# A change to a kernel

A Trainium2 kernel in Tile. Each change is traced through the code before it is run; then its result is given, and at the end why.

## The inputs

From the reference program:

~~~python
D_MODEL = 1024
BATCH = 1
SEQ = 512
DEPTH = 2
HEAD_DIM = 64
N_HEADS_MOBA = 4
N_HEADS_FOX = 4
N_HEADS_MLA = 4
N_HEADS_DIL = 4
W_MOBA = N_HEADS_MOBA * HEAD_DIM
W_FOX = N_HEADS_FOX * HEAD_DIM
W_DIL = N_HEADS_DIL * HEAD_DIM
MOBA_BLOCK = 256
MOBA_TOPK = 3
MOBA_Q_CHUNK = 64
Q_BLOCK = 128
MLA_Q_RANK = 192
MLA_KV_RANK = 128
MLA_NOPE_DIM = 64
MLA_ROPE_DIM = 32
MLA_V_DIM = 64
MLA_Q_UP = N_HEADS_MLA * (MLA_NOPE_DIM + MLA_ROPE_DIM)
MLA_KV_UP = N_HEADS_MLA * (MLA_NOPE_DIM + MLA_V_DIM)
W_MLA = N_HEADS_MLA * MLA_V_DIM
DILATED_CONFIGS = ((128, 1), (512, 4), (2048, 16))
ROPE_THETA = 10000.0
RMS_EPS = 1e-6
D_FF = -(-8 * D_MODEL // (3 * 256)) * 256
IN_SIZES = (3 * W_MOBA, 3 * W_FOX, N_HEADS_FOX, MLA_Q_RANK, MLA_KV_RANK, MLA_ROPE_DIM, 3 * W_DIL)
D_IN = 3 * W_MOBA + 3 * W_FOX + N_HEADS_FOX + MLA_Q_RANK + MLA_KV_RANK + MLA_ROPE_DIM + 3 * W_DIL
MIX_WIDTH = W_MOBA + W_FOX + W_MLA + W_DIL
kernel_name = "hybrid_parallel_heads_decoder"
def setup_inputs(seed: int = 0) -> dict:
    key = jax.random.key(seed)
    ks = jax.random.split(key, 16)
    f32 = jnp.float32
    def nrm(k, shape, fan_in):
        return jax.random.normal(k, shape, f32) * (fan_in ** -0.5)
    def gain(k, dim):
        return 1.0 + 0.02 * jax.random.normal(k, (DEPTH, dim), f32)
    x = jax.random.normal(ks[0], (BATCH, SEQ, D_MODEL), f32)
    positions = jnp.broadcast_to(jnp.arange(SEQ, dtype=jnp.int32)[None, :], (BATCH, SEQ))
    return {
        "x": x,
        "positions": positions,
        "w_in": nrm(ks[1], (DEPTH, D_MODEL, D_IN), D_MODEL),
        "b_forget": 0.1 * jax.random.normal(ks[2], (DEPTH, N_HEADS_FOX), f32),
        "g_mla_q": gain(ks[3], MLA_Q_RANK),
        "w_mla_q_up": nrm(ks[4], (DEPTH, MLA_Q_RANK, MLA_Q_UP), MLA_Q_RANK),
        "g_mla_kv": gain(ks[5], MLA_KV_RANK),
        "w_mla_kv_up": nrm(ks[6], (DEPTH, MLA_KV_RANK, MLA_KV_UP), MLA_KV_RANK),
        "w_out": nrm(ks[7], (DEPTH, MIX_WIDTH, D_MODEL), MIX_WIDTH),
        "g_pre_mix": gain(ks[8], D_MODEL),
        "g_post_mix": gain(ks[9], D_MODEL),
        "w_gate": nrm(ks[10], (DEPTH, D_MODEL, D_FF), D_MODEL),
        "w_up": nrm(ks[11], (DEPTH, D_MODEL, D_FF), D_MODEL),
        "w_down": nrm(ks[12], (DEPTH, D_FF, D_MODEL), D_FF),
        "g_pre_ffn": gain(ks[13], D_MODEL),
        "g_post_ffn": gain(ks[14], D_MODEL),
    }
def setup_inputs(seed=0):
    import zlib
    import numpy as np
    out = dict(_drawn_inputs(seed))
    spreads = {}
    factors = {'g_mla_q': 8.0, 'g_mla_kv': 7.451, 'g_post_ffn': 3.47, 'b_forget': 6.057}
    for name, (base, spread) in spreads.items():
        noise = np.random.default_rng([zlib.crc32(name.encode()), seed]).standard_normal(out[name].shape)
        drawn = base * np.exp(spread * noise) if base else spread * noise
        out[name] = __import__('jax').numpy.asarray(drawn.astype(out[name].dtype))
    for name, factor in factors.items():
        out[name] = (out[name] * factor).astype(out[name].dtype)
    return out
~~~

## The kernel

This version passes the check below.

~~~python
import math
import numpy as np
import concourse.bass as bass
import concourse.tile as tile
from concourse import mybir
from concourse._compat import with_exitstack
F32 = mybir.dt.float32
F32R = mybir.dt.float32r
I32 = mybir.dt.int32
AF = mybir.ActivationFunctionType
ALU = mybir.AluOpType
PSUM = bass.MemoryType.PSUM
P = 128
S = 512
NT = S // P
D = 1024
KD = D // P
FF = 2816
KF = FF // P
EPS = 1e-6
NEG = -1e30
C_MOBA, C_FOX, C_LAT, C_DIL = 0, 768, 1536, 1892
N_LAT = 356
NR, NTMP, NPART, WRAW, WSPL = 12, 5, 4, 5, 6
PRW = P * NT * (NT + 1) // 2
SHARE_MIX, SHARE_HEADS, SHARE_FFN = 4, 10, 2
L_CQ, L_CKV, L_KR = 4, 196, 324
K_ID, K_TRI, K_CAUSAL, K_DIL, K_SGN, K_FQ, K_FR = 0, 128, 256, 768, 1280, 1281, 1282
K_ALL = K_FR + 16
def _constants():
    c = np.zeros((P, K_ALL), np.float32)
    p = np.arange(P)
    c[:, K_ID:K_ID + P] = np.eye(P)
    c[:, K_TRI:K_TRI + P] = p[:, None] <= p[None, :]
    d = p[:, None] - np.arange(S)[None, :] + (S - P)
    c[:, K_CAUSAL:K_CAUSAL + S] = np.where(d >= 0, 0.0, NEG)
    m = (d <= 128).astype(int) + (d % 4 == 0) + (d % 16 == 0)
    c[:, K_DIL:K_DIL + S] = np.where((d >= 0) & (m > 0), np.log(np.maximum(m, 1)), NEG)
    c[:, K_SGN] = np.where(p % 64 < 32, -1.0, 1.0)
    c[:, K_FQ] = (10000.0 ** (-(p % 32) / 32.0)).astype(np.float32)
    c[:, K_FR:K_FR + 16] = (10000.0 ** (-np.arange(16) / 16.0)).astype(np.float32)
    return c
def _two_pi_parts():
    parts, rest = [], 2.0 * math.pi
    for _ in range(3):
        e = math.floor(math.log2(rest)) - 7
        v = math.floor(rest / 2.0 ** e) * 2.0 ** e
        parts.append(v)
        rest -= v
    parts.append(float(np.float32(rest)))
    return parts
def f32(ap):
    return ap.bitcast(F32)
@with_exitstack
def decoder(ctx, tc, x, positions, w_in, b_forget, g_mla_q, w_mla_q_up, g_mla_kv, w_mla_kv_up,
            w_out, g_pre_mix, g_post_mix, w_gate, w_up, w_down, g_pre_ffn, g_post_ffn, consts, out):
    nc = tc.nc
    depth = w_in.shape[0]
    keep = ctx.enter_context(tc.tile_pool(name="keep", bufs=1))
    wp = ctx.enter_context(tc.tile_pool(name="wp", bufs=1))
    small = ctx.enter_context(tc.tile_pool(name="small", bufs=8))
    ps_mm = ctx.enter_context(tc.tile_pool(name="ps_mm", bufs=3, space=PSUM))
    ps_s = ctx.enter_context(tc.tile_pool(name="ps_s", bufs=2, space=PSUM))
    ps_t = ctx.enter_context(tc.tile_pool(name="ps_t", bufs=2, space=PSUM))
    ps_o = ctx.enter_context(tc.tile_pool(name="ps_o", bufs=1, space=PSUM))
    def bank(pool, name):
        return pool.tile([P, 512], F32, name=name, tag=pool.name)
    scratch = ctx.enter_context(tc.tile_pool(name="scratch", bufs=1, space=bass.MemoryType.DRAM))
    x_mid = [scratch.tile([S, D], F32, name=f"x_mid{l}") for l in range(depth - 1)]
    def R(dt, name):
        return keep.tile([P, 512], dt, name=name, tag="ring", bufs=NR)
    def T(dt, name):
        return keep.tile([P, 512], dt, name=name, tag="temp", bufs=NTMP)
    def H(name):
        return keep.tile([P, 512], F32, name=name, tag="part", bufs=NPART)
    def slot(tag, dt, name):
        n = 6 if tag == "E" else 4
        return keep.tile([P, n, 512], dt, name=name, tag="slot" + tag)[:, 0:4, :]
    def load_x(l, t):
        xt = [R(F32, "xt") for _ in range(2)]
        src = x[0] if l == 0 else x_mid[l - 1]
        for c in range(2):
            nc.sync.dma_start(xt[c], src[t * P:(t + 1) * P, 512 * c:512 * c + 512])
        return xt
    cst = keep.tile([P, K_ALL], F32, name="cst")
    x0 = load_x(0, 0)
    nc.scalar.dma_start(cst[:, K_ID:K_TRI], consts[:, K_ID:K_TRI])
    ident = cst[:, K_ID:K_ID + P]
    tri = cst[:, K_TRI:K_TRI + P]
    ones = keep.tile([P, P], F32, name="ones")
    nc.vector.memset(ones, 1.0)
    warm = small.tile([P, 1], F32, name="warm", tag="warm", bufs=1)
    nc.scalar.activation(warm, ones[:, 0:1], AF.Square)
    mhalf = keep.tile([P, 2], F32, name="mhalf")
    nc.vector.memset(mhalf, -0.5)
    cosT = keep.tile([P, S], F32, name="cosT")
    sinT = keep.tile([P, S], F32, name="sinT")
    cosN = keep.tile([P, NT, 16], F32, name="cosN")
    sinN = keep.tile([P, NT, 16], F32, name="sinN")
    ptb = [keep.tile([P, 512], F32R, name=f"ptb{i}") for i in range(2)]
    for z in ptb:
        nc.vector.memset(f32(z[:, 0:P]), 0.0)
    def gain(src, l, queue=nc.scalar):
        g = [R(F32, "gain") for _ in range(2)]
        for c in range(2):
            queue.dma_start(g[c], src[l:l + 1, 512 * c:512 * c + 512].broadcast_to([P, 512]))
        return g
    chunk_no = [0]
    pool_share = [SHARE_MIX]
    def weights(src, shape, into=None):
        raw = wp.tile([P] + shape, F32, name="wraw", tag="wraw", bufs=WRAW)
        if into is None:
            hi = wp.tile([P] + shape, F32R, name="whi", tag="whi", bufs=WSPL)
            lo = wp.tile([P] + shape, F32R, name="wlo", tag="wlo", bufs=WSPL)
        else:
            hi, lo = into
        nc.sync.dma_start(raw, src)
        nc.scalar.copy(hi, raw)
        chunk_no[0] += 1
        if pool_share[0] and chunk_no[0] % pool_share[0] == 0:
            nc.gpsimd.tensor_tensor(lo, raw, f32(hi), op=ALU.subtract)
        else:
            nc.vector.tensor_tensor(lo, raw, f32(hi), op=ALU.subtract)
        return hi, lo
    def weights_twice(src, shape):
        raw = wp.tile([P] + shape, F32, name="wraw", tag="wraw", bufs=WRAW)
        hi = wp.tile([P] + shape, F32R, name="whi", tag="whi", bufs=WSPL)
        lo = wp.tile([P] + shape, F32R, name="wlo", tag="wlo", bufs=WSPL)
        for i in range(2):
            nc.sync.dma_start(raw[64 * i:64 * i + 64], src)
        nc.scalar.copy(hi, raw)
        nc.vector.tensor_tensor(lo[0:64], raw[0:64], f32(hi[0:64]), op=ALU.subtract)
        return hi, lo
    def w_cols(l, c0, n, k0, kn):
        return w_in[l, k0 * P:(k0 + kn) * P, c0:c0 + n].rearrange("(k p) c -> p k c", p=P)
    def weights_v(l, c0, i):
        return weights(w_cols(l, c0, 256, 2 * i, 2), [2, 256])
    last_mm = [None]
    def mm3(ps, a_hi, a_lo, b_hi, b_lo, start, stop):
        nc.tensor.matmul(ps, a_hi, b_hi, start=start, stop=False)
        nc.tensor.matmul(ps, a_hi, b_lo, start=False, stop=False)
        last_mm[0] = nc.tensor.matmul(ps, a_lo, b_hi, start=False, stop=stop)
    def pre_norm(t, xt, g, h):
        hn, r = norm_stats(xt)
        norm_scale(xt, g, hn, r)
        return norm_turn(t, norm_transpose(hn), h)
    def norm_stats(xt):
        ss = small.tile([P, 2], F32, name="ss", tag="ss")
        hn = [T(F32, "hn") for _ in range(2)]
        for j in range(2):
            square_mean(hn[j], xt[j], ss[:, j:j + 1])
        return hn, row_rstd(ss)
    def norm_scale(xt, g, hn, r):
        for j in range(2):
            nc.vector.scalar_tensor_tensor(hn[j], xt[j], r, g[j], op0=ALU.mult, op1=ALU.mult)
        return hn
    def norm_transpose(hn):
        pts = []
        for j in range(2):
            pt = bank(ps_t, "hnT")
            for k in range(4):
                nc.tensor.transpose(pt[:, k * P:(k + 1) * P], hn[j][:, k * P:(k + 1) * P], ident)
            pts.append(pt)
        return pts
    def norm_turn(t, pts, h):
        for j in range(2):
            v = pts[j].rearrange("p (k t) -> p k t", k=4)
            hi, lo = [h[i][j][:, :, t * P:(t + 1) * P] for i in range(2)]
            last = nc.scalar.copy(hi, v), nc.vector.tensor_tensor(lo, v, f32(hi), op=ALU.subtract)
        return last
    def square_mean(junk, src, ss):
        nc.scalar.activation(junk, src, AF.Square, scale=D ** -0.5, accum_out=ss)
    def row_rstd(ss):
        r = small.tile([P, 1], F32, name="rstd", tag="rstd")
        nc.gpsimd.tensor_scalar(r, ss[:, 0:1], ss[:, 1:2], EPS, op0=ALU.add, op1=ALU.add)
        nc.gpsimd.tensor_tensor(r, r, mhalf[:, 0:1], op=ALU.pow)
        return r
    def rope_tables():
        pos = T(F32, "pos")
        posn = small.tile([P, NT], F32, name="posn", tag="posn", bufs=1)
        posi = T(I32, "posi")
        posni = small.tile([P, NT], I32, name="posni", tag="posni", bufs=1)
        nc.scalar.dma_start(posi, positions[0:1, :].broadcast_to([P, S]))
        nc.scalar.dma_start(posni, positions.rearrange("o (t p) -> p (o t)", p=P))
        nc.vector.tensor_copy(pos, posi)
        nc.vector.tensor_copy(posn, posni)
        nc.vector.tensor_scalar(pos, pos, cst[:, K_FQ:K_FQ + 1], None, op0=ALU.mult)
        angn = small.tile([P, NT * 16], F32, name="angn", tag="angn", bufs=1)
        for t in range(NT):
            nc.vector.tensor_scalar(angn[:, 16 * t:16 * (t + 1)], cst[:, K_FR:K_FR + 16], posn[:, t:t + 1], None, op0=ALU.mult)
        kn = small.tile([P, NT * 16], F32, name="kn", tag="kn", bufs=1)
        magic = 1.5 * 2.0 ** 23
        pi = 3.1415925
        for ang, k, ct, st in ((angn, kn, cosN.rearrange("p t j -> p (t j)"), sinN.rearrange("p t j -> p (t j)")),
                               (pos, f32(posi), cosT, sinT)):
            nc.vector.tensor_scalar(k, ang, 1.0 / (2.0 * math.pi), magic, op0=ALU.mult, op1=ALU.add)
            nc.vector.tensor_scalar(k, k, magic, None, op0=ALU.subtract)
            for c in _two_pi_parts():
                nc.vector.scalar_tensor_tensor(ang, k, -c, ang, op0=ALU.mult, op1=ALU.add)
            nc.vector.tensor_scalar(ang, ang, pi, -pi, op0=ALU.min, op1=ALU.max)
            nc.vector.tensor_scalar(k, ang, -1.0, None, op0=ALU.mult)
            nc.vector.tensor_tensor(k, k, ang, op=ALU.max)
            nc.vector.tensor_scalar(k, k, -1.0, math.pi / 2.0, op0=ALU.mult, op1=ALU.add)
            nc.scalar.activation(ct, k, AF.Sin)
            nc.scalar.activation(st, ang, AF.Sin)
        nc.vector.tensor_scalar(sinT, sinT, cst[:, K_SGN:K_SGN + 1], None, op0=ALU.mult)
    def mixing(l, h_in, in_slots, out_slots, w_first):
        def hh(k, ts=slice(0, S)):
            return h_in[0][k // 4][:, k % 4, ts]
        def hl(k, ts=slice(0, S)):
            return h_in[1][k // 4][:, k % 4, ts]
        mix = {}
        def proj_v(c0, tag):
            w = []
            vt = new_v(tag)
            def fetch():
                w.extend(w_first if w_first and c0 == C_FOX + 512 else [weights_v(l, c0, i) for i in range(4)])
            def step(t):
                ps = bank(ps_mm, "ps_v")
                ts = slice(t * P, (t + 1) * P)
                for k in range(KD):
                    hi, lo = w[k // 2]
                    mm3(ps[:, 0:256], hh(k, ts), hl(k, ts), hi[:, k % 2, :], lo[:, k % 2, :], k == 0, k == KD - 1)
                    yield 0.33
                put_v(vt, t, ps[:, 0:256].rearrange("p (a b d) -> p a b d", a=2, b=2))
            return vt, [(None if t else fetch, lambda t=t: step(t), 2.6) for t in range(NT)]
        def new_v(tag):
            return slot(tag, F32R, "v").rearrange("p t (c d) -> p t c d", d=64)
        def put_v(vt, t, src):
            v = vt[:, t].rearrange("p (a c) d -> p a c d", a=2)
            hi, lo = v[:, :, 0:4:3, :], v[:, :, 1:3, :]
            nc.scalar.copy(hi, src)
            nc.vector.tensor_tensor(lo, src, f32(hi), op=ALU.subtract)
        def fetch_T(c0):
            return [weights(w_cols(l, c0, P, 4 * i, 4), [4, P]) for i in range(2)]
        def proj_T(w):
            ps = bank(ps_mm, "ps_qk")
            for i in range(2):
                hi, lo = w[i]
                for j in range(4):
                    k = 4 * i + j
                    mm3(ps, hi[:, j, :], lo[:, j, :], hh(k), hl(k), k == 0, k == KD - 1)
                    yield 0.65
            return ps
        def rope(ps, scale):
            a = T(F32, "rope_a")
            b = T(F32, "rope_b")
            nc.scalar.mul(a, ps, scale)
            for i in range(4):
                o = i ^ 1
                nc.sync.dma_start(b[32 * o:32 * o + 32, :], a[32 * i:32 * i + 32, :])
            nc.vector.tensor_tensor(a, a, cosT, op=ALU.mult)
            nc.gpsimd.tensor_tensor(b, b, sinT, op=ALU.mult)
            nc.vector.tensor_tensor(a, a, b, op=ALU.add)
            return a
        def q_pair(src, scale):
            r = []
            for i in range(2):
                q = R(F32R, "q_stk")
                own, oth = slice(64 * i, 64 * i + 64), slice(64 - 64 * i, 128 - 64 * i)
                nc.scalar.mul(q[own], src[own], scale)
                nc.vector.scalar_tensor_tensor(q[oth], src[own], scale, f32(q[own]), op0=ALU.mult, op1=ALU.subtract)
                r.append(q)
            return r
        def k_pair(src):
            r = []
            kl = R(F32R, "kl_stk")
            for i in range(2):
                kh = R(F32R, "kh_stk")
                own, oth = slice(64 * i, 64 * i + 64), slice(64 - 64 * i, 128 - 64 * i)
                nc.scalar.copy(kh[own], src[own])
                nc.scalar.copy(kh[oth], src[own])
                nc.vector.tensor_tensor(kl[own], src[own], f32(kh[own]), op=ALU.subtract)
                r.append((kh, kl[own]))
            return r
        def proj_qk(c0, rotary):
            passes = {}
            q = {}
            w = {}
            def fetch(j):
                w[j] = fetch_T(c0 + P * (2 * (j % 2) + j // 2))
            def step_q(i):
                ps = yield from proj_T(w[2 * i])
                q[i] = q_pair(rope(ps, 0.125), 1.0) if rotary else q_pair(ps, 0.125)
            def step_k(i):
                ps = yield from proj_T(w[2 * i + 1])
                for j, (kh, kl) in enumerate(k_pair(rope(ps, 1.0) if rotary else ps)):
                    passes[2 * i + j] = [(q[i][j], kh), (q[i][j][64 * j:64 * j + 64], kl)]
            return passes, [(lambda j=j: fetch(j), lambda j=j: (step_k if j % 2 else step_q)(j // 2), 5.2) for j in range(4)]
        units_done = [0]
        half_mix = {}
        def attention(e0, tag, passes, vt, bias, spans, outer):
            units = [(h, sp) for sp in spans for h in range(4)] if outer else [(h, sp) for h in range(4) for sp in spans]
            return [(attend(e0, tag, h, sp[0], sp[1], passes, vt, bias), sum(sp) * (sp[1] - sp[0]) + sp[1], lambda h=h: h in passes)
                    for h, sp in units]
        def run(steps):
            for fetch, go, _ in steps:
                if fetch:
                    fetch()
                for _ in go():
                    pass
        def weave(parts):
            steps = [st for _, fill in parts for st in fill]
            def stream():
                for fetch, go, _ in steps:
                    if fetch:
                        fetch()
                    yield from go()
            work = stream()
            owed = [0.0]
            def spend(cost):
                owed[0] += cost
                while owed[0] > 0:
                    got = next(work, None)
                    if got is None:
                        owed[0] = 0.0
                        return
                    owed[0] -= got
            plan = []
            for units, fill in parts:
                rate = sum(f[2] for f in fill) / sum(u[1] for u in units)
                plan += [(gen, rate * weight, ready) for gen, weight, ready in units]
            def begin(i):
                while not plan[i][2]():
                    owed[0] -= next(work)
                next(plan[i][0])
            begin(0)
            for i, (gen, cost, _) in enumerate(plan):
                if i + 1 < len(plan):
                    begin(i + 1)
                for _ in gen:
                    spend(cost / 2)
            spend(1e9)
        def attend(e0, tag, h, qa, qb, passes, vt, bias):
            neg = small.tile([P, NT], F32, name="neg", tag="neg", bufs=3)
            e = e0 + h // 2
            nq = qb - qa
            den = small.tile([P, nq], F32, name="den", tag="den", bufs=4)
            pr = keep.tile([P, PRW], F32, name="pr", tag="pr", bufs=2)
            offs = {}
            off = 0
            for qt in range(qa, qb):
                nk = (qt + 1) * P
                ps = bank(ps_s, "ps_s")
                w = max(256, nk)
                n = len(passes[h])
                for i, (a, b) in enumerate(passes[h]):
                    nc.tensor.matmul(ps[:, 0:w], a[:, qt * P:(qt + 1) * P], b[:, 0:w], start=i == 0, stop=i == n - 1)
                p = pr[:, off:off + nk]
                nc.vector.tensor_tensor_reduce(p, ps[:, 0:nk], bias(h, qt, p), scale=-1.0, scalar=3e38,
                                               op0=ALU.add, op1=ALU.min, accum_out=neg[:, qt:qt + 1])
                nc.scalar.activation(p, p, AF.Exp, bias=neg[:, qt:qt + 1], scale=-1.0, accum_out=den[:, qt - qa:qt - qa + 1])
                offs[qt] = off
                off += nk
            nc.vector.reciprocal(den, den)
            for qt in range(qa, qb):
                p = pr[:, offs[qt]:offs[qt] + (qt + 1) * P]
                nc.gpsimd.tensor_scalar(p, p, den[:, qt - qa:qt - qa + 1], 1.0, op0=ALU.mult, op1=ALU.mult)
            yield
            ncol = (qb - qa) * P
            po = bank(ps_o, "ps_o")
            ops = {}
            def turn(blocks, hi, lo):
                pt = bank(ps_t, "pT")
                for i, (kt, qt) in enumerate(blocks):
                    nc.tensor.transpose(pt[:, i * P:(i + 1) * P], pr[:, offs[qt] + kt * P:offs[qt] + (kt + 1) * P], ident)
                n = len(blocks) * P
                nc.scalar.copy(hi, pt[:, 0:n])
                nc.vector.tensor_tensor(lo, pt[:, 0:n], f32(hi), op=ALU.subtract)
            def weigh(kt):
                mh, ml, o = ops[kt]
                v = vt[:, kt, 2 * h:2 * h + 2, :].rearrange("p a d -> p (a d)")
                nc.tensor.matmul(o, v, mh, start=kt == 0, stop=False)
                nc.tensor.matmul(o, v, ml, start=False, stop=kt == qb - 1)
            def turn_last():
                hi, lo = ptb
                turn([(qb - 1, qb - 1), (qb - 2, qb - 2), (qb - 2, qb - 1)], hi[:, P:512], lo[:, P:512])
                o = po[:, ncol - 256:ncol]
                ops[qb - 1] = (hi[:, 0:256], lo[:, 0:256], o)
                ops[qb - 2] = (hi[:, 256:512], lo[:, 256:512], o)
            units_done[0] += 1
            bufs = [[pta[:, 2 * j + i, :] for i in range(2)] for j in range(2)]
            if nq == 4:
                for kt in (0, 1):
                    n = (4 - kt) * P
                    hi, lo = [z[:, 0:n] for z in bufs[kt]]
                    turn([(kt, qt) for qt in range(kt, 4)], hi, lo)
                    ops[kt] = (hi, lo, po[:, kt * P:512])
            elif qa > 0:
                hi, lo = bufs[units_done[0] % 2]
                turn([(kt, qt) for kt in (0, 1) for qt in (qa, qa + 1)], hi, lo)
                for kt in (0, 1):
                    ops[kt] = (hi[:, 256 * kt:256 * kt + 256], lo[:, 256 * kt:256 * kt + 256], po[:, 0:ncol])
            if nq == 2:
                turn_last()
            yield
            if nq == 4:
                turn_last()
            if qb > 2:
                weigh(0)
                weigh(1)
                yield
            for kt in range(qb - 2, qb):
                weigh(kt)
            cols = slice(qa * P, qb * P)
            own, oth = slice(64 * (h % 2), 64 * (h % 2) + 64), slice(64 - 64 * (h % 2), 128 - 64 * (h % 2))
            if h % 2 == 0:
                half_mix[e, qa] = (H("mixf"), H("mixt"))
            mf, mt = half_mix[e, qa]
            nc.scalar.copy(mt[own, 0:ncol], po[oth, 0:ncol])
            nc.vector.tensor_tensor(mf[own, 0:ncol], po[own, 0:ncol], mt[own, 0:ncol], op=ALU.add)
            if h % 2 == 1:
                if e0 not in mix:
                    m = slot(tag, F32R, "mix")
                    for i in range(2):
                        mix[e0 + i] = (m[:, 2 * i, :], m[:, 2 * i + 1, :])
                mh, ml = mix[e]
                nc.scalar.copy(mh[:, cols], mf[:, 0:ncol])
                nc.gpsimd.tensor_tensor(ml[:, cols], mf[:, 0:ncol], f32(mh[:, cols]), op=ALU.subtract)
        def window(col):
            return lambda h, qt, tmp: cst[:, col + (NT - 1 - qt) * P:col + S]
        vt_fox, steps = proj_v(C_FOX + 512, out_slots[0])
        latq = slot(out_slots[3], F32, "lat")
        lat = [latq[:, t, :] for t in range(NT)]
        steps[0][0]()
        lat_hi = keep.tile([P, KD, N_LAT], F32R, name="lat_hi", tag="slotE")
        lat_lo = [slot(s, F32R, "lat_lo") for s in out_slots[1:3]]
        wl = [weights(w_in[l, k * P:(k + 1) * P, C_LAT:C_LAT + N_LAT], [N_LAT],
                      into=(lat_hi[:, k, :], lat_lo[k // 4][:, k % 4, 0:N_LAT])) for k in range(KD)]
        for t in range(NT):
            for _ in steps[t][1]():
                pass
            ps = bank(ps_mm, "ps_lat")
            ts = slice(t * P, (t + 1) * P)
            for k in range(KD):
                mm3(ps[:, 0:N_LAT], hh(k, ts), hl(k, ts), *wl[k], k == 0, k == KD - 1)
            nc.scalar.copy(lat[t][:, 0:N_LAT], ps[:, 0:N_LAT])
        fox_passes, fox_qk = proj_qk(C_FOX, False)
        run(fox_qk[:1])
        if l == 0:
            with tc.issue_after(normed[0].ins):
                nc.scalar.dma_start(cst[:, K_TRI:], consts[:, K_TRI:])
        bf = small.tile([P, 4], F32, name="bf", tag="bf", bufs=1)
        nc.sync.dma_start(bf, b_forget[l:l + 1, :].broadcast_to([P, 4]))
        fg = small.tile([P, NT, 4], F32, name="fg", tag="fg", bufs=1)
        ab = small.tile([P, NT, 4], F32, name="ab", tag="fab", bufs=1)
        ex = small.tile([P, NT, 4], F32, name="ex", tag="fex", bufs=1)
        up = small.tile([P, NT, 4], F32, name="up", tag="fup", bufs=1)
        for t in range(NT):
            nc.vector.tensor_tensor(fg[:, t, :], lat[t][:, 0:4], bf, op=ALU.add)
        nc.vector.tensor_scalar(ab, fg, -1.0, None, op0=ALU.mult)
        nc.vector.tensor_tensor(ab, ab, fg, op=ALU.min)
        nc.scalar.activation(ex, ab, AF.Exp)
        nc.vector.tensor_scalar(up, ex, 1.0, None, op0=ALU.add)
        nc.vector.tensor_scalar(ab, up, -1.0, None, op0=ALU.add)
        nc.vector.tensor_tensor(ex, ex, ab, op=ALU.subtract)
        nc.scalar.activation(ab, up, AF.Ln)
        nc.vector.reciprocal(up, up)
        nc.vector.tensor_tensor(ex, ex, up, op=ALU.mult)
        nc.vector.tensor_tensor(ab, ab, ex, op=ALU.add)
        nc.vector.tensor_scalar(fg, fg, 0.0, None, op0=ALU.min)
        nc.vector.tensor_tensor(fg, fg, ab, op=ALU.subtract)
        ncb = {}
        def fox_bias(h, qt, tmp):
            if h not in ncb:
                ncb[h] = T(F32, "ncb")
                nc.sync.dma_start(ncb[h].rearrange("p (t q) -> p t q", q=P),
                                  ncd.rearrange("(t h) q -> h t q", h=4)[h:h + 1].broadcast_to([P, NT, P]))
            nk = (qt + 1) * P
            nc.vector.scalar_tensor_tensor(tmp, ncb[h][:, 0:nk], cum[:, qt, h:h + 1], window(K_CAUSAL)(h, qt, tmp),
                                           op0=ALU.add, op1=ALU.add)
            return tmp
        if l == 0:
            with tc.issue_after(normed[0].ins), tc.issue_after(normed[1].ins):
                rope_tables()
        gq = keep.tile([P, 192], F32, name="gq", tag="gq", bufs=1)
        gkv = keep.tile([P, P], F32, name="gkv", tag="gkv", bufs=1)
        nc.sync.dma_start(gq, g_mla_q[l:l + 1, :].broadcast_to([P, 192]))
        nc.sync.dma_start(gkv, g_mla_kv[l:l + 1, :].broadcast_to([P, P]))
        jk = T(F32, "jk")
        pq0, pq1 = bank(ps_t, "cq0T"), bank(ps_t, "cq1T")
        pkv = bank(ps_s, "ckvT")
        for t in range(NT):
            ss = small.tile([P, 2], F32, name="ss2", tag="ss2")
            zq, zkv = lat[t][:, L_CQ:L_CKV], lat[t][:, L_CKV:L_KR]
            nc.scalar.activation(jk[:, 0:192], zq, AF.Square, accum_out=ss[:, 0:1])
            nc.scalar.activation(jk[:, 192:320], zkv, AF.Square, accum_out=ss[:, 1:2])
            r = small.tile([P, 2], F32, name="r2", tag="r2")
            nc.gpsimd.tensor_scalar(r[:, 0:1], ss[:, 0:1], 1.0 / 192, EPS, op0=ALU.mult, op1=ALU.add)
            nc.gpsimd.tensor_scalar(r[:, 1:2], ss[:, 1:2], 1.0 / 128, EPS, op0=ALU.mult, op1=ALU.add)
            nc.gpsimd.tensor_tensor(r, r, mhalf, op=ALU.pow)
            nc.vector.scalar_tensor_tensor(zq, zq, r[:, 0:1], gq, op0=ALU.mult, op1=ALU.mult)
            nc.vector.scalar_tensor_tensor(zkv, zkv, r[:, 1:2], gkv, op0=ALU.mult, op1=ALU.mult)
            ts = slice(t * P, (t + 1) * P)
            nc.tensor.transpose(pq0[:, ts], lat[t][:, L_CQ:L_CQ + P], ident)
            nc.tensor.transpose(pq1[0:64, ts], lat[t][:, L_CQ + P:L_CKV], ident)
            nc.tensor.transpose(pkv[:, ts], zkv, ident)
        def split(src, rows=P):
            hi, lo = R(F32R, "sp_hi"), R(F32R, "sp_lo")
            nc.scalar.copy(hi[0:rows], src)
            nc.vector.tensor_tensor(lo[0:rows], src, f32(hi[0:rows]), op=ALU.subtract)
            return hi[0:rows], lo[0:rows]
        q0, kvT = split(pq0), split(pkv)
        q1 = R(F32R, "q1_stk")
        nc.scalar.copy(q1[0:64], pq1[0:64])
        nc.vector.tensor_tensor(q1[64:128], pq1[0:64], f32(q1[0:64]), op=ALU.subtract)
        run(fox_qk[1:2])
        wq0 = weights(w_mla_q_up[l, 0:P, :], [384])
        wq1 = weights_twice(w_mla_q_up[l, P:192, :], [384])
        wkv = weights(w_mla_kv_up[l], [512])
        nat = keep.tile([P, 8, 4, 96], F32, name="nat", tag="slotE")
        qn = [nat[:, t] for t in range(NT)]
        kn = [nat[:, NT + t] for t in range(NT)]
        vt_mla = new_v(out_slots[1])
        def rope_nat(x1, x2, c, s, o1, o2, t1):
            nc.vector.tensor_tensor(o1, x1, c, op=ALU.mult)
            nc.vector.tensor_tensor(t1, x2, s, op=ALU.mult)
            nc.vector.tensor_tensor(o1, o1, t1, op=ALU.subtract)
            nc.vector.tensor_tensor(o2, x2, c, op=ALU.mult)
            nc.vector.tensor_tensor(t1, x1, s, op=ALU.mult)
            nc.vector.tensor_tensor(o2, o2, t1, op=ALU.add)
        rk = small.tile([P, NT, 32], F32, name="rk", tag="rk", bufs=1)
        t4 = small.tile([P, NT, 16], F32, name="t4", tag="t4", bufs=1)
        kr = latq[:, :, L_KR:N_LAT]
        rope_nat(kr[:, :, 0:16], kr[:, :, 16:32], cosN, sinN, rk[:, :, 0:16], rk[:, :, 16:32], t4)
        for t in range(NT):
            ts = slice(t * P, (t + 1) * P)
            ps = bank(ps_mm, "ps_qup")
            mm3(ps[:, 0:384], q0[0][:, ts], q0[1][:, ts], wq0[0], wq0[1], True, False)
            nc.tensor.matmul(ps[:, 0:384], q1[:, ts], wq1[0], start=False, stop=False)
            nc.tensor.matmul(ps[:, 0:384], q1[0:64, ts], wq1[1][0:64], start=False, stop=True)
            qr = small.tile([P, 4, 32], F32, name="qr", tag="qr", bufs=2)
            t1 = small.tile([P, 4, 16], F32, name="t1", tag="t1", bufs=2)
            pv = ps[:, 0:384].rearrange("p (h d) -> p h d", h=4)
            nc.scalar.mul(qn[t][:, :, 0:64], pv[:, :, 0:64], 96.0 ** -0.5)
            nc.scalar.mul(qr, pv[:, :, 64:96], 96.0 ** -0.5)
            rope_nat(qr[:, :, 0:16], qr[:, :, 16:32], cosN[:, t, None, :].to_broadcast([P, 4, 16]),
                     sinN[:, t, None, :].to_broadcast([P, 4, 16]), qn[t][:, :, 64:80], qn[t][:, :, 80:96], t1)
            ps = bank(ps_mm, "ps_kvup")
            mm3(ps, kvT[0][:, ts], kvT[1][:, ts], wkv[0], wkv[1], True, True)
            kv = ps.rearrange("p (h c d) -> p h c d", h=4, c=2)
            nc.scalar.copy(kn[t][:, :, 0:64], kv[:, :, 0, :])
            put_v(vt_mla, t, ps.rearrange("p (a b c d) -> p a b c d", a=2, b=2, c=2)[:, :, :, 1, :])
            nc.vector.tensor_copy(kn[t][:, :, 64:96], rk[:, t, None, :].to_broadcast([P, 4, 32]))
        pta = slot(out_slots[3], F32R, "pta")
        mla_passes = {}
        def mla_head(h):
            qk = []
            for src in (qn, kn):
                pt = bank(ps_t, "natT")
                for t in range(NT):
                    nc.tensor.transpose(pt[0:96, t * P:(t + 1) * P], src[t][:, h, :], ident)
                qk.append(split(pt[0:96], 96))
            (qh, ql), (kh, kl) = qk
            mla_passes[h] = [(qh, kh), (ql, kh), (qh, kl)]
            yield 0.9
        heads = [(None, lambda h=h: mla_head(h), 0.9) for h in range(4)]
        vt_moba, v_moba = proj_v(C_MOBA + 512, out_slots[2])
        moba_passes, moba_qk = proj_qk(C_MOBA, True)
        dil_passes, dil_qk = proj_qk(C_DIL, True)
        psc = bank(ps_s, "ps_cum")
        fgs = fg.rearrange("p t h -> p (t h)")
        for u in range(NT):
            nc.tensor.matmul(psc[:, 4 * u:16], ones if u else tri, fgs[:, 0:16 - 4 * u], start=u == 0, stop=u == NT - 1)
        cum = small.tile([P, NT, 4], F32, name="cum", tag="cum", bufs=1)
        ncum = small.tile([P, NT, 4], F32, name="ncum", tag="ncum", bufs=1)
        pv = psc[:, 0:16].rearrange("p (t h) -> p t h", h=4)
        nc.vector.tensor_copy(cum, pv)
        nc.vector.tensor_scalar(ncum, pv, -1.0, None, op0=ALU.mult)
        ncd = scratch.tile([NT * 4, P], F32, name="ncd", tag="ncd", bufs=2)
        nc.sync.dma_start(ncd.rearrange("c p -> p c"), ncum.rearrange("p t h -> p (t h)"))
        run(heads[:1])
        vt_dil, v_dil = proj_v(C_DIL + 512, "E")
        causal = window(K_CAUSAL)
        early, late = [2, 3, 4, 5, 0, 1], [6, 7]
        wo = {}
        xt = []
        gains = []
        h2 = []
        park = {}
        def fetch_early(c):
            room = [None] * len(early)
            if c == 0:
                q = [slot(out_slots[i], F32R, "wearly") for i in (0, 1)]
                room = [(a[:, 2 * i, :], a[:, 2 * i + 1, :]) for a in q for i in range(2)] + [None] * 2
            for e, into in zip(early, room):
                wo[e, c] = weights(w_out[l, e * P:(e + 1) * P, 512 * c:512 * c + 512], [512], into=into)
        def fetch_late(c):
            q = slot(in_slots[1 + 2 * c], F32R, "wlate")
            for i, e in enumerate(late):
                wo[e, c] = weights(w_out[l, e * P:(e + 1) * P, 512 * c:512 * c + 512], [512],
                                   into=(q[:, 2 * i, :], q[:, 2 * i + 1, :]))
        def project(t, c, es):
            ts = slice(t * P, (t + 1) * P)
            ps = bank(ps_mm, "ps_out")
            for i, e in enumerate(es):
                mm3(ps, mix[e][0][:, ts], mix[e][1][:, ts], *wo[e, c], i == 0, i == len(es) - 1)
                yield 0.65
            return ps
        def parked(t, c):
            if c == 0:
                if not park:
                    park["q"] = slot(in_slots[2], F32, "park")
                park[t, c] = park["q"][:, t, :]
            else:
                park[t, c] = keep.tile([P, PRW], F32, name="park", tag="pr", bufs=2)[:, 0:512]
            return park[t, c]
        def step_first(t, c, es):
            ps = yield from project(t, c, es)
            nc.scalar.copy(parked(t, c), ps)
        def close(t, ys):
            ss = small.tile([P, 2], F32, name="ssp", tag="ssp")
            for c in range(2):
                jk = T(F32, "jk2")
                square_mean(jk, ys[c], ss[:, c:c + 1])
                nc.vector.tensor_tensor(park[t, c], ys[c], gains[0][c], op=ALU.mult)
            r = row_rstd(ss)
            for c in range(2):
                nc.vector.scalar_tensor_tensor(xt[t][c], park[t, c], r, xt[t][c], op0=ALU.mult, op1=ALU.add)
            hn, r = norm_stats(xt[t])
            norm_scale(xt[t], gains[1], hn, r)
            def turn(behind):
                with tc.issue_after(behind.ins):
                    norm_turn(t, norm_transpose(hn), h2)
            turns.append(turn)
        turns = []
        def prepare():
            gains.extend([gain(g_post_mix, l), gain(g_pre_ffn, l)])
            xt.extend(load_x(l, t) for t in range(NT))
            h2.extend(new_h(out_slots))
            fetch_early(1)
        def step_last(t):
            ps = yield from project(t, 1, early + late)
            parked(t, 1)
            close(t, [park[t, 0], ps])
        def step_close(t):
            for c in range(2):
                ps = yield from project(t, c, late)
                nc.vector.tensor_tensor(park[t, c], ps, park[t, c], op=ALU.add)
            close(t, [park[t, 0], park[t, 1]])
        def fetch_first():
            fetch_late(0)
            fetch_late(1)
        fox = attention(2, "M0", fox_passes, vt_fox, fox_bias, [(0, NT)], False)
        mla = attention(4, "M1", mla_passes, vt_mla, causal, [(0, NT)], False)
        moba = attention(0, "M2", moba_passes, vt_moba, causal, [(0, NT)], False)
        dil = attention(6, in_slots[0], dil_passes, vt_dil, window(K_DIL), [(0, 2), (2, 4)], True)
        pool_share[0] = SHARE_HEADS
        weave([(fox, fox_qk[2:] + v_moba + heads[1:]),
               (mla, moba_qk[:2] + v_dil),
               (moba, moba_qk[2:] + dil_qk[:1] + [(lambda: fetch_early(0), lambda: iter(()), 0)] + dil_qk[1:]),
               (dil[0:4], [(fetch_first, lambda: step_first(2, 0, early), 3.9), (None, lambda: step_first(3, 0, early), 3.9)]),
               (dil[4:8], [(None, lambda: step_first(0, 0, early + late), 5.2), (None, lambda: step_first(1, 0, early + late), 5.2),
                           (prepare, lambda: step_last(0), 5.2), (None, lambda: step_last(1), 5.2),
                           (None, lambda: step_first(2, 1, early), 5.1)])])
        run([(None, lambda: step_first(3, 1, early), 0)])
        turns[0](last_mm[0])
        run([(None, lambda: step_close(2), 0)])
        turns[1](last_mm[0])
        run([(None, lambda: step_close(3), 0)])
        return xt, h2, turns[2:]
    def ffn(l, xt, h, turns, f_slots, after):
        fq = []
        for tag in f_slots + ["M0", "M1"]:
            q = slot(tag, F32, "f")
            fq += [q[:, i, :] for i in range(4)]
        def w_of(src, j, into=(None, None)):
            cs = slice(j * P, (j + 1) * P)
            return [weights(src[l, 4 * i * P:4 * (i + 1) * P, cs].rearrange("(k p) c -> p k c", p=P), [4, P], into=into[i])
                    for i in range(2)]
        def block(ps, w, hs):
            for k in range(KD):
                hi, lo = w[k // 4]
                mm3(ps[:, hs], hi[:, k % 4, :], lo[:, k % 4, :], h[0][k // 4][:, k % 4, hs], h[1][k // 4][:, k % 4, hs],
                    k == 0, k == KD - 1)
        pool_share[0] = SHARE_FFN
        room = keep.tile([P, 6, 512], F32R, name="w_half", tag="slotE")
        room = [room[:, i, :].rearrange("p (k c) -> p k c", c=P) for i in range(4)]
        halves = [(bank(ps_mm, "ps_g"), w_of(w_gate, 0)), (bank(ps_mm, "ps_u"), w_of(w_up, 0)),
                  (bank(ps_mm, "ps_g"), w_of(w_gate, 1)), (bank(ps_o, "ps_u"), w_of(w_up, 1, (room[0:2], room[2:4])))]
        for hs in (slice(0, 256), slice(256, 512)):
            for i, (ps, w) in enumerate(halves):
                block(ps, w, hs)
                if i % 2 == 1 and turns:
                    turns.pop(0)(last_mm[0])
        pool_share[0] = 0
        for j in range(KF):
            if j < 2:
                (pg, _), (pu, _) = halves[2 * j:2 * j + 2]
            else:
                wg, pg = w_of(w_gate, j), bank(ps_mm, "ps_g")
                block(pg, wg, slice(0, 512))
                wu, pu = w_of(w_up, j), bank(ps_mm, "ps_u")
                block(pu, wu, slice(0, 512))
            f = fq[j]
            nc.scalar.activation(f, pg, AF.Silu)
            nc.vector.tensor_tensor(f, f, pu, op=ALU.mult)
        tail = 4
        gpost = gain(g_post_ffn, l)
        acc = [[bank(p, "ps_d") for p in ps] for ps in ((ps_t, ps_t), (ps_s, ps_s), (ps_mm, ps_mm), (ps_mm, ps_o))]
        def load(j, into=None, w_into=(None, None)):
            fh, fl = into or (T(F32R, "fh"), T(F32R, "fl"))
            nc.scalar.copy(fh, fq[j])
            nc.vector.tensor_tensor(fl, fq[j], f32(fh), op=ALU.subtract)
            return fh, fl, [weights(w_down[l, j * P:(j + 1) * P, 512 * c:512 * c + 512], [512], into=w_into[c]) for c in range(2)]
        def step(t, j, fh, fl, w, cs=(0, 1)):
            ts = slice(t * P, (t + 1) * P)
            for c in cs:
                mm3(acc[t][c], fh[:, ts], fl[:, ts], w[c][0], w[c][1], j == 0, j == KF - 1)
        for j in range(KF - tail):
            ops = load(j)
            for t in range(NT):
                step(t, j, *ops)
        room = [q[:, i, :] for tag in ("M2", f_slots[0], f_slots[3]) for q in [slot(tag, F32R, "tail")] for i in range(4)]
        ops = [load(KF - tail + i, room[2 * i:2 * i + 2], (room[8:10], room[10:12]) if i == tail - 1 else (None, None))
               for i in range(tail)]
        for t in range(NT):
            for c in range(2):
                for i in range(tail):
                    step(t, KF - tail + i, *ops[i], cs=(c,))
            y = [R(F32, "y") for _ in range(2)]
            ss = small.tile([P, 2], F32, name="ssp", tag="ssp")
            for c in range(2):
                jk = T(F32, "jk3")
                square_mean(jk, acc[t][c], ss[:, c:c + 1])
                nc.vector.tensor_tensor(y[c], acc[t][c], gpost[c], op=ALU.mult)
            r = row_rstd(ss)
            for c in range(2):
                nc.vector.scalar_tensor_tensor(xt[t][c], y[c], r, xt[t][c], op0=ALU.mult, op1=ALU.add)
            after(t)
    def new_h(slots):
        tiles = [slot(s, F32R, "h") for s in slots]
        return (tiles[0:2], tiles[2:4])
    set_a, set_b = ["0", "1", "2", "3"], ["4", "5", "6", "7"]
    g = gain(g_pre_mix, 0, nc.sync)
    h = new_h(set_a)
    xt = {0: x0}
    w_first = []
    with tc.manual_schedule(engines={mybir.EngineType.Activation, mybir.EngineType.DVE, mybir.EngineType.Pool}):
        st, tr = {}, {}
        for o in "s0 a0 w0 w1 t0 s1 w2 w3 a1 s2 t1 a2 s3 t2 a3 t3".split():
            t = int(o[1])
            if o[0] == "s":
                if t:
                    xt[t] = load_x(0, t)
                st[t] = norm_stats(xt[t])
            elif o[0] == "a":
                tr[t] = norm_transpose(norm_scale(xt[t], g, *st[t]))
            elif o[0] == "w":
                w_first.append(weights_v(0, C_FOX + 512, t))
            else:
                normed = norm_turn(t, tr[t], h)
    for l in range(depth):
        pool_share[0] = SHARE_MIX
        xt, h, turns = mixing(l, h, set_a, set_b, w_first if l == 0 else None)
        nxt = []
        def after(t):
            dst = out[0] if l + 1 == depth else x_mid[l]
            for c in range(2):
                nc.sync.dma_start(dst[t * P:(t + 1) * P, 512 * c:512 * c + 512], xt[t][c])
            if l + 1 < depth:
                if not nxt:
                    nxt.append(gain(g_pre_mix, l + 1))
                    nxt.append(new_h(set_b))
                pre_norm(t, xt[t], nxt[0], nxt[1])
        ffn(l, xt, h, turns, set_a, after)
        if nxt:
            h = nxt[1]
        set_a, set_b = set_b, set_a
_INS = ["x", "positions", "w_in", "b_forget", "g_mla_q", "w_mla_q_up", "g_mla_kv", "w_mla_kv_up", "w_out",
        "g_pre_mix", "g_post_mix", "w_gate", "w_up", "w_down", "g_pre_ffn", "g_post_ffn"]
def kernel(**inputs):
    import concourse.bacc as bacc
    from concourse.bass_utils import run_bass_kernel_spmd
    nc = bacc.Bacc("TRN2", target_bir_lowering=False, num_devices=1)
    arrays, args = {}, []
    named = [(n, np.ascontiguousarray(inputs[n])) for n in _INS] + [("consts", _constants())]
    for name, a in named:
        arrays[f"in_{name}_dram"] = a
        args.append(nc.dram_tensor(f"in_{name}_dram", a.shape, mybir.dt.from_np(a.dtype), kind="ExternalInput").ap())
    o = nc.dram_tensor("out_0_dram", (1, S, D), F32, kind="ExternalOutput").ap()
    with tile.TileContext(nc) as tc:
        decoder(tc, *args, o)
    r = run_bass_kernel_spmd(nc, [arrays], core_ids=[0])
    return r.results[0]["out_0_dram"]
~~~

## The check

Each version is built for the chip and then run in the instruction-level simulator with its race detector on. The run must end, and the outputs must be finite and agree with the reference within bounds. A version can fail by a data race, a semaphore race, a deadlock, NaN or inf, wrong values, a read of memory that it has not written, or a refusal by the build. The simulator fills memory that was never written with NaN and refuses most reads of bytes that still belong to an earlier tile. Tile gives a tile its slot at its first write; tiles of one tag take their slots in the order in which the code first writes them, while other ready work may be reordered; a deadlock over slots is found when the kernel is built.

## Change 1, to the kernel above

~~~diff
--- before.py
+++ after.py
@@ -21,7 +21,8 @@
 NEG = -1e30
 C_MOBA, C_FOX, C_LAT, C_DIL = 0, 768, 1536, 1892
 N_LAT = 356
-NR, NTMP, NPART, WRAW, WSPL = 12, 5, 4, 5, 6
+NR, NTMP, NPART, WRAW, WSPL = 10, 5, 2, 5, 6
+NKL = 2
 PRW = P * NT * (NT + 1) // 2
 SHARE_MIX, SHARE_HEADS, SHARE_FFN = 4, 10, 2
 L_CQ, L_CKV, L_KR = 4, 196, 324
@@ -100,6 +101,11 @@
     ptb = [keep.tile([P, 512], F32R, name=f"ptb{i}") for i in range(2)]
     for z in ptb:
         nc.vector.memset(f32(z[:, 0:P]), 0.0)
+    klz = [[keep.tile([P, 512], F32R, name=f"klz{i}{j}") for j in range(NKL)] for i in range(2)]
+    klz_turn = [0]
+    for i in range(2):
+        for z in klz[i]:
+            nc.gpsimd.memset(f32(z[64 - 64 * i:128 - 64 * i]), 0.0)
     def gain(src, l, queue=nc.scalar):
         g = [R(F32, "gain") for _ in range(2)]
         for c in range(2):
@@ -264,14 +270,16 @@
             return r
         def k_pair(src):
             r = []
-            kl = R(F32R, "kl_stk")
+            turn = klz_turn[0] % NKL
+            klz_turn[0] += 1
             for i in range(2):
                 kh = R(F32R, "kh_stk")
+                kl = klz[i][turn]
                 own, oth = slice(64 * i, 64 * i + 64), slice(64 - 64 * i, 128 - 64 * i)
                 nc.scalar.copy(kh[own], src[own])
                 nc.scalar.copy(kh[oth], src[own])
                 nc.vector.tensor_tensor(kl[own], src[own], f32(kh[own]), op=ALU.subtract)
-                r.append((kh, kl[own]))
+                r.append((kh, kl))
             return r
         def proj_qk(c0, rotary):
             passes = {}
@@ -285,7 +293,7 @@
             def step_k(i):
                 ps = yield from proj_T(w[2 * i + 1])
                 for j, (kh, kl) in enumerate(k_pair(rope(ps, 1.0) if rotary else ps)):
-                    passes[2 * i + j] = [(q[i][j], kh), (q[i][j][64 * j:64 * j + 64], kl)]
+                    passes[2 * i + j] = [(q[i][j], kh), (q[i][j], kl)]
             return passes, [(lambda j=j: fetch(j), lambda j=j: (step_k if j % 2 else step_q)(j // 2), 5.2) for j in range(4)]
         units_done = [0]
         half_mix = {}
~~~

### Trace

1. Hunks in order.
   - Constants: `NR` goes from 12 to 10 (slots of tag "ring"), `NPART` from 4 to 2 (tag "part"), and `NKL = 2` is new.
   - Setup: four persistent `[P, 512]` F32R tiles `klz[i][j]`, with one 64-partition half of each zeroed by `nc.gpsimd.memset`.
   - `k_pair`: the ring tile `kl_stk` is gone; `klz[i][turn]` is written on `own`, and the whole tile is returned.
   - `step_k`: the second score pass is now `(q[i][j], kl)` over 128 rows, where it was 64 rows.

2. Space. A `[P, 512]` 4-byte tile is 2 KiB per partition. The ring gives back 4 KiB, the part tag gives back 4 KiB, and `klz` takes 8 KiB. The total does not grow.

3. Do the zeros cover the rows that `k_pair` leaves alone? For i=0 the memset covers 64:128 and `own` is 0:64. For i=1 it covers 0:64 and `own` is 64:128. Every row is written before the first matmul. `q[j][oth]` holds the low part of q; it meets zeros, so the product stays hi times k_lo. The memset goes through `f32(...)` onto an F32R tile, the same form as for `ptb`, which also feeds matmuls. GpSimd writes SBUF here, which is allowed. Arithmetic and operands hold.

4. Can a later `k_pair` overwrite a `klz` tile before its scores are emitted? The turns per layer are fox 0,1; moba 0,1; dil 0,1. Six calls keep the parity for the next layer.
   - Moba's first call falls in the MLA part, after all fox scores.
   - Dil's first call (turn 0) is about 20.8 cost units into the moba fill, in the third moba unit; moba h=0 and h=1 were emitted by `begin(8)` and `begin(9)`.
   - Dil's second call (turn 1) comes at about 31.2, after `begin(11)` emitted moba h=3.
   - The next layer's fox call follows every dil unit.

   Reads precede overwrites in program order, and Tile tracks those tiles' dependencies, so the values stay right.

5. Tag "part" with 2 slots. An even head creates `mixf` and `mixt`; the odd head of the pair fills the other halves, and the copies into `mh`, `ml` read `mf` last. With `outer` true, dil runs h=0,1,2,3 for one span, then again, so only one pair is open at a time. The next pair waits on reads that come before it. It costs overlap but makes no cycle.

6. Ring, first half of mixing. Fox q takes 2, `q0` and `kvT` take 4, `q1` takes 1, and fox `kh` takes 2: 9 at once. After the MLA up-projections 4 remain, and head 0 brings 8. In the fox part the budget is 23.5 over four units. MLA heads 1 to 3 all fall into the last spend, before `begin(5)`: 12 tiles in program order against 10 slots. Is that a cycle? Heads 1 and 2 and the q of head 3 take 10; the k of head 3 waits. The scores of MLA h=1 need head 1, a `ps_s` bank and the `pr` slot of fox h=3, whose `turn_last` was emitted before the heads. None depends on head 3, and ready work may be reordered, so head 1 frees four slots.

7. Ring, second half of mixing. Dil holds 8 (four q, four `kh`), freed as the last span's scores are emitted. `prepare` asks for `gains` (4) and `xt` (8), 12 in all. With 10 slots, `gains` and `xt[0..2]` fill the ring and `xt[3]` waits. What can free two slots? The last use of `gains[0]` is `nc.vector.tensor_tensor(park[t, c], ys[c], gains[0][c], op=ALU.mult)` in `close(3)`. That reads `park` and `gains[0]`, not `xt[3]`. After it two slots go free and `xt[3]` loads. This place is tight, but the printed lines leave a way through.

8. Ring in `ffn`. The `xt` returned by `mixing` is the same eight ring tiles. Each is last used in `nc.vector.scalar_tensor_tensor(xt[t][c], y[c], r, xt[t][c], ...)` and in the `after(t)` that follows, so all eight live until then. `gpost = gain(g_post_ffn, l)` takes the two slots that `gains[1]` gave up. Count: 8 + 2 = 10, a full ring.

9. First trip of the last loop, t=0. `y = [R(F32, "y") for _ in range(2)]` asks for slots 11 and 12; the first write is `nc.vector.tensor_tensor(y[c], acc[t][c], gpost[c], op=ALU.mult)`. Who could free a slot?
   - `xt[0]` is freed only after its update, which reads `y`.
   - `xt[1..3]` are freed after their own updates, which read later `y` tiles of the same tag, first written after this one.
   - `gpost` is freed after the t=3 multiply, which itself writes a `y` tile.

   Every holder waits on a tile that has no slot.

10. Could reordering break this, as in steps 6 and 7? No holder has a remaining use chain that avoids `y`. Nor can `gpost` come later than `y`: the `y` write reads it. Under the old constant, 8 + 2 + 2 = 12 equals `NR`, so it fitted exactly. In layer 0 the next `gain` then took the slots of the used `y`. Removing `kl_stk` lowers only the attention phase's demand, not this one.

11. Weighing. The zero halves, the `klz` reuse, the part tag and the mixing phases close. The end of `ffn` needs 12 ring tiles live together and has 10, on every schedule and already in layer 0. The forecast is a slot deadlock, found when the kernel is built.

Verdict before the run: it deadlocks (chance of passing: 3 in 100).

### Result

The version deadlocked.

~~~text
DeadlockException: Deadlock detected!
Tile y_5825 (needed by I-5830, InstTensorTensor from kernel.py::734) is waiting for a slot of tag 'ring' of pool 'keep' (bufs=10); all of that tag's slots are held by gain_5014, gain_5015, xt_2879, xt_2880, xt_2883, xt_2884, xt_2887, xt_2888, xt_2891, xt_2892.
Tile whi_6471 (needed by I-6474, InstTensorCopy from kernel.py::124) is waiting for a slot of tag 'whi' (without tag= or offset=, a tile's tag is its name) of pool 'wp' (bufs=6); all of that tag's slots are held by whi_6068, whi_6074, whi_6080, whi_6086, whi_6339, whi_6345.
Tile wraw_6754 (needed by I-6757, InstDMACopy from kernel.py::123) is waiting for a slot of tag 'wraw' (without tag= or offset=, a tile's tag is its name) of pool 'wp' (bufs=5); all of that tag's slots are held by wraw_6470, wraw_6476, wraw_6515, wraw_6521, wraw_6528.
If the tiles on a line above must be live at the same time, raise bufs= for their tag or give some of them another tag.
  line 790, in kernel: with tile.TileContext(nc) as tc:
~~~

## Trying a fix

Steps 8 and 9 found it: `y_5825` lacks a ring slot, with `bufs=10` held by `gain_5014`, `gain_5015` and the eight `xt`. A repair must supply two slots without growing memory. Rows 22 and 23 of `fq` are never used, so `gpost` can live there.

~~~diff
--- before.py
+++ after.py
@@ -107,6 +107,6 @@
         for z in klz[i]:
             nc.gpsimd.memset(f32(z[64 - 64 * i:128 - 64 * i]), 0.0)
-    def gain(src, l, queue=nc.scalar):
-        g = [R(F32, "gain") for _ in range(2)]
+    def gain(src, l, queue=nc.scalar, into=None):
+        g = into or [R(F32, "gain") for _ in range(2)]
         for c in range(2):
             queue.dma_start(g[c], src[l:l + 1, 512 * c:512 * c + 512].broadcast_to([P, 512]))
@@ -705,5 +705,5 @@
             nc.vector.tensor_tensor(f, f, pu, op=ALU.mult)
         tail = 4
-        gpost = gain(g_post_ffn, l)
+        gpost = gain(g_post_ffn, l, into=fq[KF:])
         acc = [[bank(p, "ps_d") for p in ps] for ps in ((ps_t, ps_t), (ps_s, ps_s), (ps_mm, ps_mm), (ps_mm, ps_o))]
         def load(j, into=None, w_into=(None, None)):
~~~

Eight `xt` and two `y` make 10. The next `gain` reuses the `y` slots after the `xt[0]` update; `pre_norm` then frees `xt[0]` for the next `y`. Slot M1 stays held through t=3, before its next use as a mix tile, and no space is added. The remaining risk is a hidden ring shortage in layer 1's mixing, but layer 0 got past the same demand, so a pass is likely. Chance of passing: 88 in 100.

The patched version passed the check.

The run confirms the forecast: both layers build and the outputs agree, though the patched version was not run on a chip. The patch cures the fault. The peak at the end of `ffn` falls to ten ring tiles, and all of change 1 stays, `NR` 10 included. It gives up an earlier release of slot M1, which now waits for the last read of `gpost`. The doubt about layer 1's mixing did not come true.

## Why change 1 failed

The rule is that tiles live together need that many `bufs=` in their tag, unless a holder can leave without the waiting tile. Here none can, by the use chains of `ffn`. Before the change `NR` was 12, exactly that phase's demand, so the lines were safe with nothing to spare. Moving `kl_stk` out of the ring lowered only the attention demand.

On a chip. The build stops while the instructions are being ordered, so no program exists and nothing reaches a chip.

On a chip. The build stops while the instructions are being ordered, so no program exists and nothing reaches a chip.

The trace in hindsight. The forecast was right. Step 9 decided it: each of the ten holders was followed to a use that needs a `y`. Step 8 supplied the full ring, and step 10 closed the way out by reordering.

Step 6, "head 0 brings 8": `mla_head` calls `split` twice, two tiles each, so head 0 adds 4; with the 4 remaining the total is 8. The verdict did not use it.

The results settle the doubts of steps 6 and 7: the MLA heads and all eight `xt` tiles got slots. No second fault showed. The patched version keeps `NR` 10, `NPART` 2 and the full-height `klz` pass, and passes.

To carry over. When a tag's `bufs` is cut because one phase lost a tile, recount every other phase that shares the tag. Here the peak lay in `ffn`, with `xt`, `gpost` and `y` live together, and each holder's release should be followed to see whether it needs the waiting tile.
